# Reworked start-up of the fp32-split GEMM kernel: first weight unit loaded by row, vector loads moved to the sync queue, finer waits between ScalarE, VectorE and TensorE, fewer warm-up matmuls

A Trainium2 kernel in raw Bass, reviewed for correctness before it was run.

## The reference

~~~python
import jax, jax.numpy as jnp
from jax import lax
import numpy as np
D_MODEL = 1024
BATCH = 1
SEQ = 256
DEPTH = 1
N_HEADS = 8
HEAD_DIM = 64
ATTN_WIDTH = N_HEADS * HEAD_DIM
CONV_WIDTH = D_MODEL // 2
CONV_KERNEL = 31
MOBA_BLOCK = 256
MOBA_TOPK = 3
Q_CHUNK = 64
D_FF = 4 * D_MODEL
EPS = 1e-6
IN_COLS = 3 * ATTN_WIDTH + 2 * CONV_WIDTH + 2 * D_MODEL
kernel_name = "hybrid_moba_conformer_conv_block"
def rmsnorm(x, g):
    xf = x.astype(jnp.float32)
    y = xf * lax.rsqrt(jnp.mean(xf * xf, axis=-1, keepdims=True) + EPS)
    return (y * g.astype(jnp.float32)).astype(x.dtype)
def layernorm(x, g, b):
    xf = x.astype(jnp.float32)
    mu = jnp.mean(xf, axis=-1, keepdims=True)
    var = jnp.mean(jnp.square(xf - mu), axis=-1, keepdims=True)
    y = (xf - mu) * lax.rsqrt(var + EPS)
    return (y * g.astype(jnp.float32) + b.astype(jnp.float32)).astype(x.dtype)
def gather_blocks(blocks, idx):
    return jax.vmap(jax.vmap(lambda bl, ix: bl[ix]))(blocks, idx)
def moba_attention(q, k, v):
    b, h, s, dh = q.shape
    nb = -(-s // MOBA_BLOCK)
    s_pad = nb * MOBA_BLOCK
    pad = [(0, 0), (0, 0), (0, s_pad - s), (0, 0)]
    kb = jnp.pad(k, pad).reshape(b, h, nb, MOBA_BLOCK, dh)
    vb = jnp.pad(v, pad).reshape(b, h, nb, MOBA_BLOCK, dh)
    scale = dh ** -0.5
    k_mean = jnp.mean(kb.astype(jnp.float32), axis=3)
    gate = jnp.einsum('bhsd,bhnd->bhsn', q.astype(jnp.float32), k_mean)
    q_blk = jnp.arange(s) // MOBA_BLOCK
    past = jnp.arange(nb)[None, :] < q_blk[:, None]
    gate = jnp.where(past, gate, -jnp.inf)
    k_sel = max(1, min(MOBA_TOPK, nb - 1))
    top_val, top_idx = lax.top_k(gate, k_sel)
    sel_valid = jnp.isfinite(top_val)
    pos_in_block = jnp.arange(MOBA_BLOCK)
    n_chunks = s // Q_CHUNK
    def chunk(i):
        s0 = i * Q_CHUNK
        qc = lax.dynamic_slice_in_dim(q, s0, Q_CHUNK, axis=2)
        idx = lax.dynamic_slice_in_dim(top_idx, s0, Q_CHUNK, axis=2)
        ok = lax.dynamic_slice_in_dim(sel_valid, s0, Q_CHUNK, axis=2)
        k_g = gather_blocks(kb, idx)
        v_g = gather_blocks(vb, idx)
        own = s0 // MOBA_BLOCK
        k_own = lax.dynamic_index_in_dim(kb, own, axis=2, keepdims=False)
        v_own = lax.dynamic_index_in_dim(vb, own, axis=2, keepdims=False)
        l_sel = jnp.einsum('bhcd,bhckld->bhckl', qc, k_g).astype(jnp.float32) * scale
        l_sel = jnp.where(ok[..., None], l_sel, -jnp.inf)
        l_own = jnp.einsum('bhcd,bhld->bhcl', qc, k_own).astype(jnp.float32) * scale
        qpos = s0 + jnp.arange(Q_CHUNK)
        causal = (own * MOBA_BLOCK + pos_in_block)[None, :] <= qpos[:, None]
        l_own = jnp.where(causal, l_own, -jnp.inf)
        logits = jnp.concatenate([l_sel.reshape(b, h, Q_CHUNK, k_sel * MOBA_BLOCK), l_own], axis=-1)
        p = jax.nn.softmax(logits, axis=-1)
        p_sel = p[..., :k_sel * MOBA_BLOCK].reshape(b, h, Q_CHUNK, k_sel, MOBA_BLOCK)
        p_own = p[..., k_sel * MOBA_BLOCK:]
        o = (jnp.einsum('bhckl,bhckld->bhcd', p_sel, v_g.astype(jnp.float32))
             + jnp.einsum('bhcl,bhld->bhcd', p_own, v_own.astype(jnp.float32)))
        return o.astype(q.dtype)
    out = lax.map(chunk, jnp.arange(n_chunks))
    return out.transpose(1, 2, 0, 3, 4).reshape(b, h, s, dh)
def conformer_conv(u, w_dw, b_dw, ln_g, ln_b):
    a, g = jnp.split(u, 2, axis=-1)
    z = a * jax.nn.sigmoid(g)
    z = lax.conv_general_dilated(
        z, w_dw[:, None, :].astype(z.dtype), window_strides=(1,),
        padding=[(CONV_KERNEL - 1, 0)],
        dimension_numbers=('NWC', 'WIO', 'NWC'),
        feature_group_count=CONV_WIDTH) + b_dw
    z = layernorm(z, ln_g, ln_b)
    return jax.nn.silu(z)
def setup_inputs(seed: int = 0) -> dict:
    key = jax.random.key(seed)
    ks = jax.random.split(key, 20)
    n = jax.random.normal
    f = jnp.float32
    return {
        "x": n(ks[0], (BATCH, SEQ, D_MODEL), f),
        "g_mix": 1.0 + 0.02 * n(ks[1], (DEPTH, D_MODEL), f),
        "w_in": n(ks[2], (DEPTH, D_MODEL, IN_COLS), f) * D_MODEL ** -0.5,
        "b_glu": 0.02 * n(ks[3], (DEPTH, 2 * CONV_WIDTH), f),
        "w_dw": n(ks[4], (DEPTH, CONV_KERNEL, CONV_WIDTH), f) * CONV_KERNEL ** -0.5,
        "b_dw": 0.02 * n(ks[5], (DEPTH, CONV_WIDTH), f),
        "ln_g": 1.0 + 0.02 * n(ks[6], (DEPTH, CONV_WIDTH), f),
        "ln_b": 0.02 * n(ks[7], (DEPTH, CONV_WIDTH), f),
        "w_conv_pw": n(ks[8], (DEPTH, CONV_WIDTH, D_MODEL), f) * CONV_WIDTH ** -0.5,
        "b_conv_pw": 0.02 * n(ks[9], (DEPTH, D_MODEL), f),
        "w_attn_up": n(ks[10], (DEPTH, ATTN_WIDTH, D_MODEL), f) * ATTN_WIDTH ** -0.5,
        "w_out": n(ks[11], (DEPTH, D_MODEL, D_MODEL), f) * D_MODEL ** -0.5,
        "g_ffn": 1.0 + 0.02 * n(ks[12], (DEPTH, D_MODEL), f),
        "w_ff1": n(ks[13], (DEPTH, D_MODEL, D_FF), f) * D_MODEL ** -0.5,
        "w_ff2": n(ks[14], (DEPTH, D_FF, D_MODEL), f) * D_FF ** -0.5,
        "g_final": 1.0 + 0.02 * n(ks[15], (D_MODEL,), f),
    }
def reference(x, g_mix, w_in, b_glu, w_dw, b_dw, ln_g, ln_b, w_conv_pw, b_conv_pw,
              w_attn_up, w_out, g_ffn, w_ff1, w_ff2, g_final):
    b, s, _ = x.shape
    c_q = ATTN_WIDTH
    c_k = 2 * ATTN_WIDTH
    c_v = 3 * ATTN_WIDTH
    c_u = c_v + 2 * CONV_WIDTH
    c_ga = c_u + D_MODEL
    for l in range(DEPTH):
        h = rmsnorm(x, g_mix[l])
        proj = h @ w_in[l]
        q = proj[..., :c_q].reshape(b, s, N_HEADS, HEAD_DIM).transpose(0, 2, 1, 3)
        k = proj[..., c_q:c_k].reshape(b, s, N_HEADS, HEAD_DIM).transpose(0, 2, 1, 3)
        v = proj[..., c_k:c_v].reshape(b, s, N_HEADS, HEAD_DIM).transpose(0, 2, 1, 3)
        u = proj[..., c_v:c_u] + b_glu[l]
        gate_a = jax.nn.sigmoid(proj[..., c_u:c_ga])
        gate_c = jax.nn.sigmoid(proj[..., c_ga:])
        o = moba_attention(q, k, v).transpose(0, 2, 1, 3).reshape(b, s, ATTN_WIDTH)
        branch_a = o @ w_attn_up[l]
        cz = conformer_conv(u, w_dw[l], b_dw[l], ln_g[l], ln_b[l])
        branch_c = cz @ w_conv_pw[l] + b_conv_pw[l]
        merged = gate_a * branch_a + gate_c * branch_c
        x = x + merged @ w_out[l]
        h = rmsnorm(x, g_ffn[l])
        x = x + jnp.square(jax.nn.relu(h @ w_ff1[l])) @ w_ff2[l]
    return rmsnorm(x, g_final)
_drawn_inputs = setup_inputs
def setup_inputs(seed=0):
    import zlib
    import numpy as np
    out = dict(_drawn_inputs(seed))
    spreads = {}
    factors = {'g_mix': 6.01,
     'b_glu': 8.0,
     'b_dw': 12.966,
     'ln_g': 26.14,
     'ln_b': 26.5,
     'b_conv_pw': 18.977,
     'g_ffn': 8.832,
     'g_final': 8.102}
    for name, (base, spread) in spreads.items():
        noise = np.random.default_rng([zlib.crc32(name.encode()), seed]).standard_normal(out[name].shape)
        drawn = base * np.exp(spread * noise) if base else spread * noise
        out[name] = __import__('jax').numpy.asarray(drawn.astype(out[name].dtype))
    for name, factor in factors.items():
        out[name] = (out[name] * factor).astype(out[name].dtype)
    return out
~~~

## The kernel before

This version passed the check below.

Parts that the change does not touch are left out, as marked.

~~~python
from contextlib import ExitStack
import concourse.bass as bass
from concourse import mybir
P = 128
T = 256
TT = T // P
D = 1024
KD = D // P
HEADS, HD = 8, 64
A = HEADS * HD
C = D // 2
CC = C // P
TAPS = 31
F = 4 * D
W = 512
HK = 4
EPS = 1e-6
SCALE = HD ** -0.5
MASKED = -1e30
SLOTS = 4
WARM = 9
WARM_AGAIN = 5
AHEAD = 3
AHEAD_LOOP = 2
ORDER = [3, 4, 0, 1, 2, 5, 6, 7, 8]
UG, Q, K, V, GA, GC = 1, 2, 3, 4, 5, 7
U_ATTN = 2 * len(ORDER)
U_CONV = U_ATTN + 2
U_OUT = U_CONV + 2
U_FF = U_OUT + 4
FB = F // W
U_LOOP = U_FF + 2
U_LAST = U_LOOP + 4 * (FB - 1)
UNITS = U_LAST + 2
assert U_LOOP % SLOTS == 0
S_VEC = 1
GLU_AT = {2: 0, 4: 1}
S_QT, S_KT = 6, 8
S_ATT = 9
PAIRS = HEADS // 2
S_OLO = S_ATT + 6
S_GATE = 14
S_LN = 16
S_SILU = U_ATTN
CONV = [(tap, c) for tap in range(1, 10) for c in (0, 1)]
CONV += [(tap, c) for tap in range(1, 10) for c in (2, 3)]
CONV += [(tap, c) for tap in range(10, TAPS) for c in range(4)]
CONV_AT = {2: 6, 3: 12, 4: 9, 5: 9, 6: 9, 7: 9, 8: 9, 9: 6, 10: 8, 11: 8, 12: 8, 13: 12, 14: 10, 15: 5}
assert len(CONV) == sum(CONV_AT.values()) == (TAPS - 1) * 4
F32 = mybir.dt.float32
F32R = mybir.dt.float32r
BF16 = mybir.dt.bfloat16
ALU = mybir.AluOpType
ACT = mybir.ActivationFunctionType
AX = mybir.AxisListType
V_BGLU, V_BDW, V_LNG, V_LNB, V_GFFN = 0, 8, 12, 16, 20
VROWS = 28
def conv_share(step):
    first = sum(CONV_AT[m] for m in CONV_AT if m < step)
    return range(first, first + CONV_AT.get(step, 0))
def conv_before(m):
    tap, c = CONV[m]
    return CONV.index((tap - 1, c)) if tap > 1 else None
def build(nc, x, g_mix, w_in, b_glu, w_dw, b_dw, ln_g, ln_b, w_conv_pw, b_conv_pw,
          w_attn_up, w_out, g_ffn, w_ff1, w_ff2, g_final, out):
    x_v = x.rearrange("b (t p) d -> p (b t) d", p=P)
    out_v = out.rearrange("b (t p) d -> p (b t) d", p=P)
    win_v = w_in.rearrange("l (c p) n -> p (l c) n", p=P)
    wattn_v = w_attn_up.rearrange("l (c p) n -> p (l c) n", p=P)
    wconv_v = w_conv_pw.rearrange("l (c p) n -> p (l c) n", p=P)
    wout_v = w_out.rearrange("l (c p) n -> p (l c) n", p=P)
    wff1_v = w_ff1.rearrange("l (c p) n -> p (l c) n", p=P)
    wff2_v = w_ff2.rearrange("l (f c p) n -> (l f) p c n", p=P, c=HK)
    def unit_source(n):
        if n < U_ATTN:
            b, half = divmod(n, 2)
            rows = win_v[:, HK * half:HK * half + HK]
            return rows[:, :, ORDER[b] * W:ORDER[b] * W + W]
        if n < U_OUT:
            v = wattn_v if n < U_CONV else wconv_v
# ... lines 81 to 90 left out
    with ExitStack() as ctx:
        def sb(name, shape, dt=F32):
            return ctx.enter_context(nc.sbuf_tensor(name, shape, dt))
        def sem(name):
            return ctx.enter_context(nc.semaphore(name))
        raw = sb("raw", [P, SLOTS, HK, W])
        w_hi = sb("w_hi", [P, SLOTS, HK, W], F32R)
        w_lo = sb("w_lo", [P, SLOTS, HK, W], F32R)
        a_hi = sb("a_hi", [P, KD, T], F32R)
        a_lo = sb("a_lo", [P, KD, T], F32R)
        b_both = sb("b_both", [P, KD, 2, T], F32R)
        b_hi, b_lo = b_both[:, :, 0], b_both[:, :, 1]
# ... lines 103 to 105 left out
        v_nat = sb("v_nat", [P, TT, A])
        qk_t = sb("qk_t", [P, 2, CC, T])
        probs = sb("probs", [P, 768])
        probs_t = sb("probs_t", [P, 768])
        o_t = sb("o_t", [P, CC, T])
        PAD = TAPS - 1
        z = sb("z", [P, CC, PAD + T])
        conv = sb("conv", [P, CC, T])
        zn = sb("zn", [P, TT, C])
        gmix = sb("gmix", [P, KD])
        vec = sb("vec", [P, VROWS])
        dw = sb("dw", [P, TAPS * CC])
        gfin_bc = sb("gfin_bc", [P, D])
        ident = sb("ident", [P, P])
# ... lines 120 to 133 left out
        rinv = sb("rinv", [P, PAIRS, 4])
        gmix_rows = o_t[0:KD, 2, 0:P]
        vec_rows = o_t[0:VROWS, 0, 0:P]
        dw_rows = o_t[0:TAPS * CC, 1, 0:P]
        bias_bc = gfin_bc
        hid = nat[:, 0, :].rearrange("p (c t) -> p c t", c=4)
        hid_sq = nat[:, 1, :].rearrange("p (c t) -> p c t", c=4)
        silu_x = zn[:, :, :].rearrange("p t c -> p (t c)").rearrange("p (c t) -> p c t", c=CC)
        ps = ctx.enter_context(nc.psum_tensor("ps", [P, 8, W], F32))
        TB, SB0 = 4, 6
        def x_chunk(k):
            bank = (4, 5, 2, 3)[k // 2]
            return ps[:, bank, k % 2 * T:k % 2 * T + T]
        def tile_chunks(bank, t):
            return ps[:, bank + t, :].rearrange("p (c t) -> p c t", c=4)
        def o_pair():
            return ps[:, TB + 1, T:2 * T]
        def chunks(bank):
            return ps[:, bank:bank + 2, :].rearrange("p b n -> p (b n)").rearrange("p (c t) -> p c t", c=4)
        raw_full = [sem(f"raw_full{i}") for i in range(SLOTS)]
        x_full = [sem(f"x_full{t}") for t in range(TT)]
        first_full = sem("first_full")
        first_hi = [sem(f"first_hi{k}") for k in range(2)]
        first_lo = sem("first_lo")
        second_full = sem("second_full")
        second_hi = sem("second_hi")
        second_lo = sem("second_lo")
        third_full = sem("third_full")
        third_hi = sem("third_hi")
        third_lo = sem("third_lo")
        fourth_full = sem("fourth_full")
        fourth_hi = sem("fourth_hi")
        fourth_lo = sem("fourth_lo")
        gmix_full = sem("gmix_full")
        gmix_tr = sem("gmix_tr")
        gmix_made = sem("gmix_made")
        zero_made = sem("zero_made")
        tile_done = sem("tile_done")
        vec_full = sem("vec_full")
        bc_full = sem("bc_full")
        hi_made = sem("hi_made")
        lo_made = sem("lo_made")
        used = sem("used")
        const_made = sem("const_made")
# ... lines 178 to 180 left out
        x_tr = sem("x_tr")
        xt_hi = sem("xt_hi")
        xt_lo = sem("xt_lo")
        sq_made = sem("sq_made")
# ... lines 185 to 244 left out
        block = ctx.enter_context(nc.Block())
        def raw_count(n):
            return 16 * (n // SLOTS + 2)
        @block.sync
        def _(sp):
            def load(n, source):
                if n >= SLOTS:
                    sp.wait_ge(lo_made, n - SLOTS + 1)
                sp.dma_start(raw[:, n % SLOTS], source).then_inc(raw_full[n % SLOTS], 16)
            def load_halves(n, rows, full):
                for part in range(2):
                    sp.dma_start(raw[:, n, rows, part * W // 2:(part + 1) * W // 2],
                                 glu_source(n, part)[:, rows]).then_inc(full, 16)
            for t in range(TT):
                sp.dma_start(res[:, t], x_v[:, t]).then_inc(x_full[t], 16)
            load_halves(0, slice(0, 2), first_full)
            load_halves(0, slice(2, HK), raw_full[0])
            load_halves(1, slice(0, 2), second_full)
            load_halves(1, slice(2, HK), raw_full[1])
            load_halves(2, slice(0, 2), third_full)
            load_halves(2, slice(2, HK), raw_full[2])
            load_halves(3, slice(0, 2), fourth_full)
            load_halves(3, slice(2, HK), raw_full[3])
            for n in range(4, U_LOOP):
                load(n, unit_source(n))
                if n == 8:
                    sp.dma_start(bias_bc[:], b_conv_pw.to_broadcast([P, D])).then_inc(bias_full, 16)
                if n == U_LOOP - 1:
                    sp.wait_ge(bias_set, 2 * TT)
                    sp.dma_start(gfin_bc[:], g_final.rearrange("(a d) -> a d", a=1).to_broadcast([P, D])).then_inc(bc_full, 16)
            with sp.Fori(0, FB - 1) as i:
                for j in range(4):
                    if j < 2:
                        source = wff1_v[:, HK * j:HK * j + HK, bass.ds(i * W + W, W)]
                    else:
                        source = wff2_v[bass.ds(i, 1), :, :, (j - 2) * W:(j - 1) * W].rearrange("f p c n -> p (f c) n")
                    sp.wait_ge(lo_made, i * 4 + (U_LOOP + j - SLOTS + 1))
                    sp.dma_start(raw[:, j], source).then_inc(raw_full[j], 16)
            for j in range(2):
                load(U_LAST + j, wff2_v[FB - 1, :, :, j * W:j * W + W])
            for t in range(TT):
                sp.wait_ge(out_made, t + 1)
                sp.dma_start(out_v[:, t, 0:W], res[:, t, 0:W]).then_inc(stored, 16)
            sp.wait_ge(stored, 32 * TT)
        @block.gpsimd
        def _(pool):
# ... lines 291 to 302 left out
            def inverse_root(k, source, count):
                pool.wait_ge(ms_made, count)
                n = source.shape[1]
                nc.gpsimd.tensor_tensor(rstd[:, k, 0:n], source, half_neg[:, 0:n], ALU.pow).then_inc(rstd_made, 1)
            inverse_root(0, ms[:, 0], 1)
            inverse_root(1, ln_var[:], 2)
            for t in range(TT):
                inverse_root(3 + t, ms[:, 2, t:t + 1], 4 + t)
        @block.scalar
        def _(act):
            act.dma_start(gmix_rows, g_mix.rearrange("l (c p) -> (l c) p", p=P)).then_inc(gmix_full, 16)
            def high(n):
                act.wait_ge(raw_full[n % SLOTS], raw_count(n))
                if n >= SLOTS:
                    act.wait_ge(used, n - SLOTS + 1)
                part = slice(0, HK) if n > 3 else slice(2, HK)
                nc.scalar.copy(w_hi[:, n % SLOTS, part], raw[:, n % SLOTS, part]).then_inc(hi_made, 1)
            act.wait_ge(zero_made, 1)
            nc.scalar.activation(first_sig[:], zero_b[:, 0:1], ACT.Sigmoid)
            for row, v in ((V_BGLU, b_glu), (V_BDW, b_dw), (V_LNG, ln_g), (V_LNB, ln_b), (V_GFFN, g_ffn)):
                rows = v.shape[1] // P
                act.dma_start(o_t[row:row + rows, 0, 0:P], v.rearrange("l (c p) -> (l c) p", p=P)).then_inc(vec_full, 16)
            act.dma_start(dw_rows, w_dw.rearrange("l j (c p) -> (l j c) p", p=P)).then_inc(vec_full, 16)
            def square_input(t):
                nc.scalar.activation(nat[:, t], res[:, t], ACT.Square, accum_out=sq_sum[:, 0, t:t + 1]).then_inc(sq_made, 1)
            act.wait_ge(gmix_tr, 1)
            nc.scalar.copy(gmix[:], ps[:, SB0, 0:KD]).then_inc(gmix_made, 1)
            act.wait_ge(gmix_made, 1)
            for pair in range(4):
                act.wait_ge(x_tr, pair + 1)
                for k in (2 * pair, 2 * pair + 1):
                    nc.scalar.activation(a_hi[:, k], x_chunk(k), ACT.Copy, scale=gmix[:, k:k + 1]).then_inc(xt_hi, 1)
                if pair == 1:
                    act.wait_ge(first_full, 32)
                    nc.scalar.copy(w_hi[:, 0, 1], raw[:, 0, 1]).then_inc(first_hi[1], 1)
                    act.wait_ge(x_full[0], 16)
                    square_input(0)
                    high(0)
                if pair == 2:
                    act.wait_ge(second_full, 32)
                    nc.scalar.copy(w_hi[:, 1, 0:2], raw[:, 1, 0:2]).then_inc(second_hi, 1)
            high(1)
            act.wait_ge(third_full, 32)
            nc.scalar.copy(w_hi[:, 2, 0:2], raw[:, 2, 0:2]).then_inc(third_hi, 1)
            act.wait_ge(x_full[1], 16)
            square_input(1)
            high(2)
            act.wait_ge(fourth_full, 32)
            nc.scalar.copy(w_hi[:, 3, 0:2], raw[:, 3, 0:2]).then_inc(fourth_hi, 1)
            def take(b):
                bank = 2 * (b % 2)
                act.wait_ge(used, 2 * b + 2)
                if b == 0:
                    act.wait_ge(rstd_made, 1)
                if b == Q:
                    act.wait_ge(glu_tr, CC)
                if b == GA:
                    dst, fn = gates[:, 0, :, 0:W], ACT.Copy
                elif b < 2 or b in (Q, K):
                    dst, fn = nat[:, :, (b % 2) * W:(b % 2) * W + W], ACT.Copy
                elif b == V:
                    dst, fn = v_nat[:], ACT.Copy
# ... lines 365 to 370 left out
            def qk_out(i, bank):
                act.wait_ge(qk_tr, i + 1)
                nc.scalar.copy(qk_t[:, i], chunks(bank)).then_inc(qk_made, 1)
            def exps(p):
                act.wait_ge(nbias_made, p + 1)
# ... lines 376 to 393 left out
            def o_out(p):
                act.wait_ge(pv_done, p + 1)
                nc.scalar.copy(o_t[:, p], o_pair()).then_inc(ot_made, 1)
            def probs_out(p):
                act.wait_ge(p_tr, p + 1)
                if p:
                    act.wait_ge(pv_done, p)
                nc.scalar.copy(probs_t[:], ps[:, TB:TB + 2, :].rearrange("p b n -> p (b n)")[:, 0:768]).then_inc(pt_made, 1)
            def set_bias(col):
                act.wait_ge(bias_full, 16)
                for t in range(TT):
                    act.wait_ge(m_attn, 2 * col + t + 1)
                    nc.scalar.copy(ps[:, 2 * (1 - col) + t], bias_bc[:, col * W:col * W + W]).then_inc(bias_set, 1)
            for n in range(U_LOOP):
                if n == U_ATTN + 1:
                    set_bias(0)
                if n == S_VEC:
                    take(0)
                    act.wait_ge(vec_tr, 1)
                    nc.scalar.copy(vec[:], ps[:, SB0 + 1, 0:VROWS]).then_inc(vec_made, 1)
                    nc.scalar.copy(dw[:], ps[:, SB0 + 1, P:P + TAPS * CC]).then_inc(vec_made, 1)
                    high(AHEAD)
                if n and n + AHEAD < U_LOOP + AHEAD_LOOP and n not in GLU_AT:
                    high(n + AHEAD)
                if n in GLU_AT:
                    act.wait_ge(vec_made, 1)
                    for c in (2 * GLU_AT[n], 2 * GLU_AT[n] + 1):
                        act.wait_ge(glu_tr, c + 1)
                        nc.scalar.activation(conv[:, c], ps[:, TB + c, T:2 * T], ACT.Sigmoid,
                                             bias=vec[:, V_BGLU + CC + c:V_BGLU + CC + c + 1]).then_inc(glu_sig, 1)
                    high(n + AHEAD)
                    act.wait_ge(vec_made, 2)
                    act.wait_ge(const_made, 4)
                    for c in (2 * GLU_AT[n], 2 * GLU_AT[n] + 1):
                        act.wait_ge(z_made, c + 1)
                        nc.scalar.activation(conv[:, c], z[:, c, 0:T], ACT.Identity, scale=dw[:, c:c + 1],
                                             bias=vec[:, V_BDW + c:V_BDW + c + 1]).then_inc(conv_first, 1)
                if n == U_CONV:
                    set_bias(1)
# ... lines 433 to 453 left out
                if n == S_OLO:
                    act.wait_ge(ot_made, PAIRS)
                    nc.scalar.copy(b_hi[:, 0:CC], o_t[:]).then_inc(o_hi, 1)
                if n == S_SILU:
                    for c in range(CC):
                        act.wait_ge(zn_tr, 1)
                        nc.scalar.activation(conv[:, c], chunks(SB0)[:, c], ACT.Sigmoid, bias=vec[:, V_LNB + c:V_LNB + c + 1],
                                             scale=vec[:, V_LNG + c:V_LNG + c + 1]).then_inc(silu_sig, 1)
                    for half in range(2):
                        act.wait_ge(silu_made, half + 1)
                        pair = slice(2 * half, 2 * half + 2)
                        nc.scalar.copy(b_hi[:, CC + 2 * half:CC + 2 * half + 2], silu_x[:, pair]).then_inc(cz_hi, 1)
                if n in (U_CONV + 1, U_OUT):
                    col, bank = n - U_CONV - 1, (TB, SB0)[n - U_CONV - 1]
                    for t in range(TT):
                        act.wait_ge(m_tr, 2 * col + t + 1)
                        nc.scalar.copy(a_hi[:, 4 * col:4 * col + 4, t * P:t * P + P], tile_chunks(bank, t)).then_inc(m_hi, 1)
                if n in (U_OUT + 3, U_FF):
                    half = 0 if n == U_OUT + 3 else 1
                    act.wait_ge(h_tr, half + 1)
                    for c in range(4):
                        k = 4 * half + c
                        nc.scalar.activation(b_hi[:, k], chunks(2 - 2 * half)[:, c], ACT.Copy,
                                             scale=vec[:, V_GFFN + k:V_GFFN + k + 1]).then_inc(h_hi, 1)
                if n == U_FF:
                    for t in range(TT):
                        nc.scalar.activation(nat[:, t], res[:, t], ACT.Square,
                                             accum_out=sq_sum[:, 1, t:t + 1]).then_inc(sq_made, 1)
            def cross_out(blocks, units):
                for half in range(2):
                    if half == 0:
                        act.wait_ge(ff1_half, blocks)
                    else:
                        act.wait_ge(used, units)
                    nc.scalar.copy(hid[:, 2 * half:2 * half + 2],
                                   ps[:, TB + 2 * half:TB + 2 * half + 2, T:2 * T]).then_inc(cross_made, 1)
            def hidden_high(dst, blocks):
                act.wait_ge(square_made, blocks)
                nc.scalar.copy(dst[:, 0:4], hid_sq).then_inc(f_hi, 1)
            act.wait_ge(sq_made, 2 * TT)
            cross_out(1, U_LOOP)
            with act.Fori(0, FB - 1) as i:
                for j in range(4):
                    slot = (j + AHEAD_LOOP) % SLOTS
                    act.wait_ge(raw_full[slot], i * 16 + raw_count(U_LOOP + j + AHEAD_LOOP))
                    act.wait_ge(used, i * 4 + (U_LOOP + j + AHEAD_LOOP - SLOTS + 1))
                    nc.scalar.copy(w_hi[:, slot], raw[:, slot]).then_inc(hi_made, 1)
                    if j == 0:
                        act.wait_ge(used, i * 4 + U_LOOP)
                        hidden_high(a_hi, i + 1)
                    if j == 1:
                        act.wait_ge(square_made, i + 1)
# ... lines 506 to 514 left out
                nc.scalar.activation(res[:, t, W:D], gates[:, 0, t, W:D], ACT.Copy,
                                     scale=rstd[:, 3 + t, 0:1]).then_inc(out_made_act, 1)
                act.wait_ge(out_made_act, t + 1)
                act.dma_start(out_v[:, t, W:D], res[:, t, W:D]).then_inc(stored, 16)
        @block.vector
        def _(dve):
            def low(n):
                dve.wait_ge(hi_made, n + 1)
                nc.vector.tensor_tensor(w_lo[:, n % SLOTS], raw[:, n % SLOTS], w_hi[:, n % SLOTS].bitcast(F32),
                                        ALU.subtract).then_inc(lo_made, 1)
            nc.vector.memset(zero_b[:], 0.0).then_inc(zero_made, 1)
            def low_pair(n, pair, made):
                part = slice(2 * pair, 2 * pair + 2)
                nc.vector.tensor_tensor(w_lo[:, n, part], raw[:, n, part], w_hi[:, n, part].bitcast(F32),
                                        ALU.subtract).then_inc(made, 1)
            dve.wait_ge(gmix_made, 1)
            for pair in range(4):
                dve.wait_ge(xt_hi, 2 * pair + 2)
                for k in (2 * pair, 2 * pair + 1):
                    nc.vector.scalar_tensor_tensor(out=a_lo[:, k], in0=x_chunk(k), scalar=gmix[:, k:k + 1],
                                                   in1=a_hi[:, k].bitcast(F32), op0=ALU.mult,
                                                   op1=ALU.subtract).then_inc(xt_lo, 1)
                    if k == 0:
                        dve.wait_ge(first_full, 32)
                        nc.vector.tensor_copy(w_hi[:, 0, 0], raw[:, 0, 0]).then_inc(first_hi[0], 1)
                if pair == 0:
                    dve.wait_ge(first_hi[0], 1)
                    dve.wait_ge(first_hi[1], 1)
                    low_pair(0, 0, first_lo)
                if pair == 1:
                    dve.wait_ge(hi_made, 1)
                    low_pair(0, 1, lo_made)
                if pair == 2:
                    dve.wait_ge(second_hi, 1)
                    low_pair(1, 0, second_lo)
                if pair == 3:
                    dve.wait_ge(hi_made, 2)
                    low_pair(1, 1, lo_made)
            dve.wait_ge(third_hi, 1)
            low_pair(2, 0, third_lo)
            dve.wait_ge(sq_made, TT)
            nc.vector.tensor_scalar(ms[:, 0], sq_sum[:, 0, 0:TT], 1.0 / D, EPS, ALU.mult, ALU.add).then_inc(ms_made, 1)
            dve.wait_ge(hi_made, 3)
            low_pair(2, 1, lo_made)
            dve.wait_ge(fourth_hi, 1)
            low_pair(3, 0, fourth_lo)
            dve.wait_ge(hi_made, 4)
            low_pair(3, 1, lo_made)
            def conv_products(step):
                for m in conv_share(step):
                    tap, c = CONV[m]
                    if tap == 1:
                        dve.wait_ge(conv_first, c + 1)
                    else:
                        dve.wait_ge(conv_step, conv_before(m) + 1)
                    w = tap * CC + c
                    nc.vector.scalar_tensor_tensor(out=conv[:, c], in0=z[:, c, tap:tap + T], scalar=dw[:, w:w + 1],
                                                   in1=conv[:, c], op0=ALU.mult, op1=ALU.add).then_inc(conv_step, 1)
            def row_max(p):
# ... lines 574 to 593 left out
            for n in range(U_LOOP):
                if n in GLU_AT:
                    dve.wait_ge(vec_made, 2)
                    for c in (2 * GLU_AT[n], 2 * GLU_AT[n] + 1):
                        dve.wait_ge(glu_sig, c + 1)
                        nc.vector.scalar_tensor_tensor(out=z[:, c, PAD:PAD + T], in0=ps[:, TB + c, 0:T],
                                                       scalar=vec[:, V_BGLU + c:V_BGLU + c + 1], in1=conv[:, c],
                                                       op0=ALU.add, op1=ALU.mult).then_inc(z_made, 1)
                    dve.wait_ge(z_made, 2 * GLU_AT[n] + 2)
# ... lines 603 to 619 left out
                if n == S_SILU:
                    dve.wait_ge(zn_tr, 1)
                    for half in range(2):
                        dve.wait_ge(silu_sig, 2 * half + 2)
                        for c in (2 * half, 2 * half + 1):
                            nc.vector.tensor_scalar(silu_x[:, c], chunks(SB0)[:, c], vec[:, V_LNG + c:V_LNG + c + 1],
                                                    vec[:, V_LNB + c:V_LNB + c + 1], ALU.mult, ALU.add).then_inc(silu_lin, 1)
                        dve.wait_ge(silu_lin, 2 * half + 2)
                        pair = slice(2 * half, 2 * half + 2)
                        nc.vector.tensor_tensor(silu_x[:, pair], silu_x[:, pair], conv[:, pair], ALU.mult).then_inc(silu_made, 1)
                    for half in range(2):
                        pair = slice(2 * half, 2 * half + 2)
# ... lines 632 to 708 left out
            with dve.Fori(0, FB - 1) as i:
                for j in range(4):
                    slot = (j + AHEAD_LOOP) % SLOTS
                    dve.wait_ge(hi_made, i * 4 + (U_LOOP + j + AHEAD_LOOP + 1))
                    nc.vector.tensor_tensor(w_lo[:, slot], raw[:, slot], w_hi[:, slot].bitcast(F32),
                                            ALU.subtract).then_inc(lo_made, 1)
                    if j == 0:
                        hidden_low(a_hi, a_lo, i + 1)
# ... lines 717 to 723 left out
            for t in range(TT):
# ... lines 725 to 740 left out
                nc.vector.tensor_scalar(res[:, t, 0:W], gates[:, 0, t, 0:W], rstd[:, 3 + t, 0:1], None,
                                        ALU.mult).then_inc(out_made, 1)
        @block.tensor
        def _(pe):
            def transpose(dst, src):
                return nc.tensor.transpose(dst, src, ident[0:src.shape[0], 0:src.shape[0]])
            def transpose_chunks(bank, source):
                for c in range(4):
                    for t in range(TT):
                        last = transpose(chunks(bank)[:, c, t * P:t * P + P], source(t, c))
                return last
            def products(slot, k, hi, lo, bank, t, start, stop, seeded=False):
                dst = ps[:, bank]
                tok = slice(t * P, t * P + P)
                nc.tensor.matmul(dst, lo[:, tok], w_hi[:, slot, k], start=start, stop=False, skip_group_check=seeded)
                nc.tensor.matmul(dst, hi[:, tok], w_hi[:, slot, k], start=False, stop=False, skip_group_check=seeded)
                return nc.tensor.matmul(dst, hi[:, tok], w_lo[:, slot, k], start=False, stop=stop, skip_group_check=seeded)
            def weights(n):
                pe.wait_ge(hi_made, n + 1)
                pe.wait_ge(lo_made, n + 1)
            def unit(n, hi, lo, first, bank, start, stop, between=None, place=HK - 1, tiles=False,
                     seeded=False):
                weights(n)
                for t in range(TT):
                    for k in range(HK):
                        last = products(n % SLOTS, k, hi[:, first + k], lo[:, first + k], bank(t), t,
                                        start and k == 0, stop and k == HK - 1, seeded)
                        if tiles and t == 0 and k == HK - 1:
                            last.then_inc(tile_done, 1)
                        if t == 0 and k == place and between is not None:
                            between()
                last.then_inc(used, 1)
            pe.wait_ge(zero_made, 1)
            for _ in range(WARM):
                nc.tensor.matmul(ps[:, 0], zero_b[:, 0:P], zero_b[:], start=True, stop=True)
            pe.wait_ge(ident_made, 1)
            pe.wait_ge(gmix_full, 16)
            transpose(ps[:, SB0, 0:KD], gmix_rows).then_inc(gmix_tr, 1)
            for t in range(TT):
                pe.wait_ge(x_full[t], 16)
                for k in range(KD):
                    last = transpose(x_chunk(k)[:, t * P:t * P + P], res[:, t, k * P:k * P + P])
                    if t == TT - 1 and k % 2 == 1:
                        last.then_inc(x_tr, 1)
            for _ in range(WARM_AGAIN):
                nc.tensor.matmul(ps[:, 0], zero_b[:, 0:P], zero_b[:], start=True, stop=True)
            def high_products(n, k):
                for t in range(TT):
                    tok = slice(t * P, t * P + P)
                    nc.tensor.matmul(ps[:, t], a_lo[:, HK * n + k, tok], w_hi[:, n, k], start=n == 0 and k == 0, stop=False)
                    nc.tensor.matmul(ps[:, t], a_hi[:, HK * n + k, tok], w_hi[:, n, k], start=False, stop=False)
            def low_products(n, k):
                for t in range(TT):
                    tok = slice(t * P, t * P + P)
                    last = nc.tensor.matmul(ps[:, t], a_hi[:, HK * n + k, tok], w_lo[:, n, k], start=False,
                                            stop=n == 1 and k == HK - 1)
                return last
            for k in (0, 1):
                pe.wait_ge(xt_lo, k + 1)
                pe.wait_ge(first_hi[k], 1)
                high_products(0, k)
            pe.wait_ge(first_lo, 1)
            for k in (0, 1):
                low_products(0, k)
            pe.wait_ge(xt_lo, 4)
            pe.wait_ge(hi_made, 1)
            for k in (2, 3):
                high_products(0, k)
            pe.wait_ge(lo_made, 1)
            for k in (2, 3):
                last = low_products(0, k)
            last.then_inc(used, 1)
            pe.wait_ge(xt_lo, 6)
            pe.wait_ge(second_hi, 1)
            for k in (0, 1):
                high_products(1, k)
            pe.wait_ge(second_lo, 1)
            for k in (0, 1):
                low_products(1, k)
            pe.wait_ge(xt_lo, KD)
            pe.wait_ge(hi_made, 2)
            for k in (2, 3):
                high_products(1, k)
            pe.wait_ge(lo_made, 2)
            for k in (2, 3):
                last = low_products(1, k)
            last.then_inc(used, 1)
            def scores(p):
                for s, at, keys in ((1, 0, 256), (0, 256, 128)):
                    for h in range(2):
                        rows = slice(HD * h, HD * h + HD)
                        last = nc.tensor.matmul(ps[:, SB0 + h, at:at + keys], qk_t[rows, 0, p, s * P:s * P + P],
                                                qk_t[rows, 1, p, 0:keys], start=True, stop=True)
                last.then_inc(scored, 1)
            def probs_transposed(p):
# ... lines 836 to 845 left out
            def values(p):
# ... lines 847 to 849 left out
                for kb in range(2):
                    for h in range(2):
                        head = slice(HD * (2 * p + h), HD * (2 * p + h) + HD)
                        at = 3 * h * P + 2 * P * kb
                        last = nc.tensor.matmul(o_pair()[HD * h:HD * h + HD, kb * P:T], v_nat[:, kb, head],
                                                probs_t[:, at:at + T - kb * P], start=kb == 0, stop=kb == 1)
                last.then_inc(pv_done, 1)
# ... lines 857 to 862 left out
                            col = hb * W + part * (W // 2) + c % 2 * P
                            last = transpose(ps[:, TB + c, part * T + t * P:part * T + t * P + P], nat[:, t, col:col + P])
                    last.then_inc(glu_tr, 1)
            for n in range(1, U_ATTN):
                b, half = divmod(n, 2)
                if half == 0 and b >= 2:
                    pe.wait_ge(evac, b - 1)
                if n == 2:
                    pe.wait_ge(third_lo, 1)
                if n == 3:
                    pe.wait_ge(fourth_lo, 1)
                if n > 1:
                    unit(n, a_hi, a_lo, HK * half, lambda t: 2 * (b % 2) + t, half == 0, half == 1,
                         (lambda: glu_transposed(GLU_AT[n])) if n in GLU_AT else None)
                if n == S_VEC:
                    pe.wait_ge(vec_full, 16 * 6)
                    transpose(ps[:, SB0 + 1, 0:VROWS], vec_rows)
                    transpose(ps[:, SB0 + 1, P:P + TAPS * CC], dw_rows).then_inc(vec_tr, 1)
                if n == S_QT:
                    pe.wait_ge(evac, Q + 1)
                    pe.wait_ge(z_made, CC)
                    transpose_chunks(TB, lambda t, c: nat[:, t, c * P:c * P + P]).then_inc(qk_tr, 1)
                if n == S_KT:
                    pe.wait_ge(evac, K + 1)
                    transpose_chunks(SB0, lambda t, c: nat[:, t, W + c * P:W + c * P + P]).then_inc(qk_tr, 1)
                if S_ATT <= n < S_ATT + PAIRS:
                    if n == S_ATT:
                        pe.wait_ge(qk_made, 2)
                    else:
                        pe.wait_ge(exp_made, n - S_ATT)
                    scores(n - S_ATT)
# ... lines 894 to 899 left out
                if n == S_LN:
                    pe.wait_ge(conv_step, (TAPS - 1) * CC)
                    pe.wait_ge(ot_made, PAIRS)
                    for t in range(TT):
                        for c in range(CC):
                            last = transpose(ps[:, TB + t, c * P:c * P + P], conv[:, c, t * P:t * P + P])
                    last.then_inc(conv_tr, 1)
# ... lines 907 to 923 left out
            for col in range(2):
                pe.wait_ge(bias_set, 2 * col + 2)
                pe.wait_ge(cz_lo, 2)
                unit(U_CONV + col, b_hi, b_lo, CC, lambda t: 2 * (1 - col) + t, False, True,
                     (lambda: merged_transposed(0, TB)) if col == 1 else None, tiles=True, seeded=True)
            for half in range(2):
                for col in range(2):
# ... lines 931 to 933 left out
                    else:
                        pe.wait_ge(m_lo, 4)
                    unit(U_OUT + 2 * half + col, a_hi, a_lo, HK * half, lambda t: 2 * (1 - col) + t, half == 0, half == 1,
                         ((lambda: merged_transposed(1, SB0)) if half == 0 and col == 0 else
                          (lambda: res_transposed(0)) if half == 1 and col == 1 else None),
# ... lines 939 to 959 left out
            def hidden_block(i, first):
                for j in range(4):
                    pe.wait_ge(hi_made, i * 4 + (U_LOOP + j + 1))
                    pe.wait_ge(lo_made, i * 4 + (U_LOOP + j + 1))
                    if j < 2:
                        up(j, j, sums=i * 2 if j == 0 else None)
# ... lines 966 to 982 left out
_INS = ['x', 'g_mix', 'w_in', 'b_glu', 'w_dw', 'b_dw', 'ln_g', 'ln_b', 'w_conv_pw', 'b_conv_pw',
        'w_attn_up', 'w_out', 'g_ffn', 'w_ff1', 'w_ff2', 'g_final']
_OUTS = [((1, 256, 1024), 'float32')]
def kernel(**inputs):
# ... lines 987 to 992 left out
    for name in _INS:
        a = _np.ascontiguousarray(inputs[name])
        arrays[f"in_{name}_dram"] = a
        args.append(nc.dram_tensor(f"in_{name}_dram", a.shape, _mybir.dt.from_np(a.dtype), kind="ExternalInput").ap())
    for i, (shape, dtype) in enumerate(_OUTS):
        dt = _mybir.dt.from_np(_np.dtype(dtype))
        args.append(nc.dram_tensor(f"out_{i}_dram", shape, dt, kind="ExternalOutput").ap())
# ... lines 1000 to 1004 left out
~~~

## The change

The change shortens the kernel's opening. The first weight rows get one semaphore each, so rounding them can start as soon as each row lands. VectorE follows the input chunks one at a time, and for the first two chunks TensorE does too and multiplies the high part of a chunk before its low part is ready. The small vector loads move from the ScalarE queue to the sync queue behind the third weight unit, with the depthwise weights split into 112 and 12 rows, the larger part being a multiple of 16. The squares for the first norm move later, and the warm-up matmuls drop to 7 and 3.

~~~diff
--- before.py
+++ after.py
@@ -17,10 +17,10 @@
 EPS = 1e-6
 SCALE = HD ** -0.5
 MASKED = -1e30
 SLOTS = 4
-WARM = 9
-WARM_AGAIN = 5
+WARM = 7
+WARM_AGAIN = 3
 AHEAD = 3
 AHEAD_LOOP = 2
 ORDER = [3, 4, 0, 1, 2, 5, 6, 7, 8]
 UG, Q, K, V, GA, GC = 1, 2, 3, 4, 5, 7
@@ -54,8 +54,9 @@
 ACT = mybir.ActivationFunctionType
 AX = mybir.AxisListType
 V_BGLU, V_BDW, V_LNG, V_LNB, V_GFFN = 0, 8, 12, 16, 20
 VROWS = 28
+DW_ROWS = 112
 def conv_share(step):
     first = sum(CONV_AT[m] for m in CONV_AT if m < step)
     return range(first, first + CONV_AT.get(step, 0))
 def conv_before(m):
@@ -151,9 +152,9 @@
         def chunks(bank):
             return ps[:, bank:bank + 2, :].rearrange("p b n -> p (b n)").rearrange("p (c t) -> p c t", c=4)
         raw_full = [sem(f"raw_full{i}") for i in range(SLOTS)]
         x_full = [sem(f"x_full{t}") for t in range(TT)]
-        first_full = sem("first_full")
+        first_full = [sem(f"first_full{k}") for k in range(2)]
         first_hi = [sem(f"first_hi{k}") for k in range(2)]
         first_lo = sem("first_lo")
         second_full = sem("second_full")
         second_hi = sem("second_hi")
@@ -256,14 +257,20 @@
                     sp.dma_start(raw[:, n, rows, part * W // 2:(part + 1) * W // 2],
                                  glu_source(n, part)[:, rows]).then_inc(full, 16)
             for t in range(TT):
                 sp.dma_start(res[:, t], x_v[:, t]).then_inc(x_full[t], 16)
-            load_halves(0, slice(0, 2), first_full)
+            for k in range(2):
+                load_halves(0, slice(k, k + 1), first_full[k])
             load_halves(0, slice(2, HK), raw_full[0])
             load_halves(1, slice(0, 2), second_full)
             load_halves(1, slice(2, HK), raw_full[1])
             load_halves(2, slice(0, 2), third_full)
             load_halves(2, slice(2, HK), raw_full[2])
+            for row, v in ((V_BGLU, b_glu), (V_BDW, b_dw), (V_LNG, ln_g), (V_LNB, ln_b), (V_GFFN, g_ffn)):
+                rows = v.shape[1] // P
+                sp.dma_start(o_t[row:row + rows, 0, 0:P], v.rearrange("l (c p) -> (l c) p", p=P)).then_inc(vec_full, 16)
+            for rows in (slice(0, DW_ROWS), slice(DW_ROWS, TAPS * CC)):
+                sp.dma_start(dw_rows[rows], w_dw.rearrange("l j (c p) -> (l j c) p", p=P)[rows]).then_inc(vec_full, 16)
             load_halves(3, slice(0, 2), fourth_full)
             load_halves(3, slice(2, HK), raw_full[3])
             for n in range(4, U_LOOP):
                 load(n, unit_source(n))
@@ -318,12 +325,8 @@
                 part = slice(0, HK) if n > 3 else slice(2, HK)
                 nc.scalar.copy(w_hi[:, n % SLOTS, part], raw[:, n % SLOTS, part]).then_inc(hi_made, 1)
             act.wait_ge(zero_made, 1)
             nc.scalar.activation(first_sig[:], zero_b[:, 0:1], ACT.Sigmoid)
-            for row, v in ((V_BGLU, b_glu), (V_BDW, b_dw), (V_LNG, ln_g), (V_LNB, ln_b), (V_GFFN, g_ffn)):
-                rows = v.shape[1] // P
-                act.dma_start(o_t[row:row + rows, 0, 0:P], v.rearrange("l (c p) -> (l c) p", p=P)).then_inc(vec_full, 16)
-            act.dma_start(dw_rows, w_dw.rearrange("l j (c p) -> (l j c) p", p=P)).then_inc(vec_full, 16)
             def square_input(t):
                 nc.scalar.activation(nat[:, t], res[:, t], ACT.Square, accum_out=sq_sum[:, 0, t:t + 1]).then_inc(sq_made, 1)
             act.wait_ge(gmix_tr, 1)
             nc.scalar.copy(gmix[:], ps[:, SB0, 0:KD]).then_inc(gmix_made, 1)
@@ -331,23 +334,24 @@
             for pair in range(4):
                 act.wait_ge(x_tr, pair + 1)
                 for k in (2 * pair, 2 * pair + 1):
                     nc.scalar.activation(a_hi[:, k], x_chunk(k), ACT.Copy, scale=gmix[:, k:k + 1]).then_inc(xt_hi, 1)
+                if pair == 0:
+                    act.wait_ge(first_full[1], 32)
+                    nc.scalar.copy(w_hi[:, 0, 1], raw[:, 0, 1]).then_inc(first_hi[1], 1)
                 if pair == 1:
-                    act.wait_ge(first_full, 32)
-                    nc.scalar.copy(w_hi[:, 0, 1], raw[:, 0, 1]).then_inc(first_hi[1], 1)
-                    act.wait_ge(x_full[0], 16)
-                    square_input(0)
                     high(0)
                 if pair == 2:
                     act.wait_ge(second_full, 32)
                     nc.scalar.copy(w_hi[:, 1, 0:2], raw[:, 1, 0:2]).then_inc(second_hi, 1)
             high(1)
             act.wait_ge(third_full, 32)
             nc.scalar.copy(w_hi[:, 2, 0:2], raw[:, 2, 0:2]).then_inc(third_hi, 1)
+            act.wait_ge(x_full[0], 16)
+            square_input(0)
+            high(2)
             act.wait_ge(x_full[1], 16)
             square_input(1)
-            high(2)
             act.wait_ge(fourth_full, 32)
             nc.scalar.copy(w_hi[:, 3, 0:2], raw[:, 3, 0:2]).then_inc(fourth_hi, 1)
             def take(b):
                 bank = 2 * (b % 2)
@@ -526,18 +530,17 @@
             def low_pair(n, pair, made):
                 part = slice(2 * pair, 2 * pair + 2)
                 nc.vector.tensor_tensor(w_lo[:, n, part], raw[:, n, part], w_hi[:, n, part].bitcast(F32),
                                         ALU.subtract).then_inc(made, 1)
+            dve.wait_ge(first_full[0], 32)
+            nc.vector.tensor_copy(w_hi[:, 0, 0], raw[:, 0, 0]).then_inc(first_hi[0], 1)
             dve.wait_ge(gmix_made, 1)
             for pair in range(4):
-                dve.wait_ge(xt_hi, 2 * pair + 2)
                 for k in (2 * pair, 2 * pair + 1):
+                    dve.wait_ge(xt_hi, k + 1)
                     nc.vector.scalar_tensor_tensor(out=a_lo[:, k], in0=x_chunk(k), scalar=gmix[:, k:k + 1],
                                                    in1=a_hi[:, k].bitcast(F32), op0=ALU.mult,
                                                    op1=ALU.subtract).then_inc(xt_lo, 1)
-                    if k == 0:
-                        dve.wait_ge(first_full, 32)
-                        nc.vector.tensor_copy(w_hi[:, 0, 0], raw[:, 0, 0]).then_inc(first_hi[0], 1)
                 if pair == 0:
                     dve.wait_ge(first_hi[0], 1)
                     dve.wait_ge(first_hi[1], 1)
                     low_pair(0, 0, first_lo)
@@ -551,12 +554,12 @@
                     dve.wait_ge(hi_made, 2)
                     low_pair(1, 1, lo_made)
             dve.wait_ge(third_hi, 1)
             low_pair(2, 0, third_lo)
+            dve.wait_ge(hi_made, 3)
+            low_pair(2, 1, lo_made)
             dve.wait_ge(sq_made, TT)
             nc.vector.tensor_scalar(ms[:, 0], sq_sum[:, 0, 0:TT], 1.0 / D, EPS, ALU.mult, ALU.add).then_inc(ms_made, 1)
-            dve.wait_ge(hi_made, 3)
-            low_pair(2, 1, lo_made)
             dve.wait_ge(fourth_hi, 1)
             low_pair(3, 0, fourth_lo)
             dve.wait_ge(hi_made, 4)
             low_pair(3, 1, lo_made)
@@ -783,23 +786,26 @@
                     if t == TT - 1 and k % 2 == 1:
                         last.then_inc(x_tr, 1)
             for _ in range(WARM_AGAIN):
                 nc.tensor.matmul(ps[:, 0], zero_b[:, 0:P], zero_b[:], start=True, stop=True)
+            def half_products(n, k, a, start=False):
+                for t in range(TT):
+                    nc.tensor.matmul(ps[:, t], a[:, HK * n + k, t * P:t * P + P], w_hi[:, n, k], start=start, stop=False)
             def high_products(n, k):
-                for t in range(TT):
-                    tok = slice(t * P, t * P + P)
-                    nc.tensor.matmul(ps[:, t], a_lo[:, HK * n + k, tok], w_hi[:, n, k], start=n == 0 and k == 0, stop=False)
-                    nc.tensor.matmul(ps[:, t], a_hi[:, HK * n + k, tok], w_hi[:, n, k], start=False, stop=False)
+                half_products(n, k, a_lo)
+                half_products(n, k, a_hi)
             def low_products(n, k):
                 for t in range(TT):
                     tok = slice(t * P, t * P + P)
                     last = nc.tensor.matmul(ps[:, t], a_hi[:, HK * n + k, tok], w_lo[:, n, k], start=False,
                                             stop=n == 1 and k == HK - 1)
                 return last
             for k in (0, 1):
+                pe.wait_ge(xt_hi, k + 1)
+                pe.wait_ge(first_hi[k], 1)
+                half_products(0, k, a_hi, start=k == 0)
                 pe.wait_ge(xt_lo, k + 1)
-                pe.wait_ge(first_hi[k], 1)
-                high_products(0, k)
+                half_products(0, k, a_lo)
             pe.wait_ge(first_lo, 1)
             for k in (0, 1):
                 low_products(0, k)
             pe.wait_ge(xt_lo, 4)
@@ -874,9 +880,9 @@
                 if n > 1:
                     unit(n, a_hi, a_lo, HK * half, lambda t: 2 * (b % 2) + t, half == 0, half == 1,
                          (lambda: glu_transposed(GLU_AT[n])) if n in GLU_AT else None)
                 if n == S_VEC:
-                    pe.wait_ge(vec_full, 16 * 6)
+                    pe.wait_ge(vec_full, 16 * 7)
                     transpose(ps[:, SB0 + 1, 0:VROWS], vec_rows)
                     transpose(ps[:, SB0 + 1, P:P + TAPS * CC], dw_rows).then_inc(vec_tr, 1)
                 if n == S_QT:
                     pe.wait_ge(evac, Q + 1)
~~~

## The check

The check is the build for the chip, then a run in the instruction-level simulator with its race detector on. The run must end, and the outputs must be finite and agree with the reference within bounds. The ways it can end:

A. it passes
B. a data race: two accesses to the same memory (SBUF, PSUM or DRAM) that nothing orders, a PSUM bank conflict among them
C. a semaphore race: a wait that different increments can meet, or an increment or clear that is not ordered with a wait and can change what the wait sees
D. deadlock or hang: instructions wait on each other for ever, whether the build finds the cycle, the simulator stops, or the run times out
E. NaN or inf turns up in an output or on the way
F. wrong values: finite, but they differ from the reference by more than the check allows
G. a read of memory that was never written or still holds another tile's data, or an access out of bounds
H. the build refuses the kernel: no space, an operand or instruction that the hardware rules do not allow, or a check of the builder such as low-precision accumulation
I. the chip stops the program with an error

## The review, before the run

**Loads and counts.** These hold.
- `first_full[k]` gets two DMAs of 16 each, and both waits ask for 32. `raw_full[0]` still gets 32, which is `raw_count(0)`.
- `vec_full` gets five vectors plus two `dw_rows` pieces, so 7 × 16 = 112, matching `16 * 7`. Rows 0:112 and 112:124 cover `TAPS * CC` = 124, and `(l j c)` merges into rows of stride 128.
- The moved loads stand before SP's first wait (`load(4, ...)` on `lo_made`). They write regions of `o_t` that nothing else has used yet.

**Weight slot 0.** VectorE copies row 0 after `first_full[0]`. ScalarE copies row 1 after `first_full[1]`. `low_pair(0, 0, first_lo)` waits for both `first_hi`, so the DMA of row 1 is ordered through ScalarE. `load(4)` waits for `lo_made` 1, which follows every reader of raw slot 0.

**Deadlock.** PE needs `xt_hi` 1 and `first_hi[0]`, then `xt_lo` 1, `first_hi[1]` and `first_lo`. None of these producers waits on a PE product. ScalarE now runs third copy, square 0, `high(2)`, square 1, fourth copy. VectorE consumes `third_hi`, `hi_made` 3, `sq_made` 2, `fourth_hi` in that order. `take(0)` still gets `rstd_made` through `ms_made`. No cycle.

**PSUM accumulation.** Only `half_products(0, 0, a_hi, start=True)` opens banks 0 and 1. Every later product has `start=False`, and the closing `stop` is unchanged. The warm-up matmuls end before it in PE order. Taking the high product before the low one changes only fp32 rounding.

**`nat` and `sq_sum`.** Both squares precede `take(0)`, which is ordered after them through `sq_made`, `ms_made` and `rstd_made`.

**Input chunks in PSUM: the least trusted place.** `x_chunk(k)` uses bank `(4, 5, 2, 3)[k // 2]` with halves at `k % 2 * T`, so chunks 2p and 2p+1 share one 2 KiB bank on all 128 partitions.

ScalarE reads them back to back: `nc.scalar.activation(a_hi[:, k], x_chunk(k), ...)`, each incrementing `xt_hi`. The old VectorE wait was `xt_hi >= 2 * pair + 2`, so ScalarE had left the bank before VectorE read either half. The new wait is `dve.wait_ge(xt_hi, k + 1)`.

For k = 0, VectorE may start when `xt_hi` is 1 and reads bank 4, columns 0:256. ScalarE then goes straight on to chunk 1, bank 4, columns 256:512. It waits for nothing from VectorE, and VectorE has not waited for `xt_hi` 2. The same gap occurs at k = 2, 4 and 6 in banks 5, 2 and 3.

The bytes are disjoint and both accesses are reads. The Trainium skill's "PSUM — Partial Sum Buffer" page nevertheless says that ScalarE and VectorE may not touch one bank and quadrant together. It names reads against reads and disjoint columns, and says they raise a collision and return wrong data.

At k = 0 the overlap is likely in time too. VectorE's row copy is now in front, so both engines can be released by the same finished activation, and each then reads 256 columns.

The silu stage supports this reading. VectorE waits for `silu_sig >= 2 * half + 2` before its `tensor_scalar` on `chunks(SB0)`, although that instruction does not use the sigmoid. The wait keeps VectorE out of the bank until ScalarE has read both of its chunks. The GLU stage puts each channel chunk in its own bank, so its per-chunk wait is safe.

The odd chunks are safe, because by `xt_hi` 2p+2 ScalarE has moved to another bank. PE's writes to these banks ended before `x_tr`.

The remaining doubt is whether the detector reports a conflict between two reads.

A 0.18, B 0.73, C 0.02, D 0.02, E 0.01, F 0.01, G 0.01, H 0.01, I 0.01.

Forecast: B

## The result

The version failed with a data race.

~~~text
PsumBankConflict: PSUM bank conflict (core 0): DVE READ(ps) and the earlier Activation READ(ps) both use PSUM bank 4, partitions 0-31, and nothing orders them: the earlier instruction is Activation instruction #5 and engine DVE is only synchronized with Activation instructions through #4. Two engines may not access one 2048-byte PSUM bank within the same 32-partition quadrant at the same time, reads included and whether or not their bytes overlap (here partitions 0-127 on Activation and 0-127 on DVE): the bank is one single-ported RAM per partition and the hardware does not arbitrate. On trn2 the NEFF runs to completion and NRT reports TRAINIUM_NC_ERROR_TYPE_PSUM_COLLISION (NRT_EXEC_COMPLETED_WITH_ERR, code 1004), a colliding read can return corrupted data and a colliding Activation or DVE write is mostly dropped; measured for every pairing of a PE write, an Activation read or write and a DVE read or write in one block, clean across quadrants and across banks. Order the two with a semaphore wait, or put them on different banks. (neuron-cc's scheduler fences such pairs, in a pass concourse does not run; Tile serializes the accesses to each PSUM bank.)
Prior Instruction I-216 : ACT Activation out=[dt.float32r@a_hi_set+256:[[2048, 128], [1, 256]]] in=[dt.float32@ps_set+2304:[[4096, 128], [1, 256]], 0, dt.float32@gmix_set+1:[[8, 128], [1, 1]], 0] func=ActivationFunctionType.Copy  update:S[xt_hi]++1
Current Instruction I-570 : DVE TensorScalarPtr wait:S[xt_hi]>=1 out=[dt.float32r@a_lo_set:[[2048, 128], [1, 256]]] in=[dt.float32@ps_set+2048:[[4096, 128], [1, 256]], dt.float32@gmix_set:[[8, 128], [1, 1]], dt.float32@a_hi_set:[[2048, 128], [1, 256]]] op0=AluOpType.mult reverse0=False op1=AluOpType.subtract reverse1=False apply_transpose=False is_tensor_scalar_addr=False is_scalar_tensor_tensor=True is_tensor_tensor_scan=False negate_second_output=False  update:S[xt_lo]++1
~~~

## The repair

A later version passed the same check. Against the failing version:

~~~diff
--- before.py
+++ after.py
@@ -137,19 +137,19 @@
         vec_rows = o_t[0:VROWS, 0, 0:P]
         dw_rows = o_t[0:TAPS * CC, 1, 0:P]
         bias_bc = gfin_bc
         hid = nat[:, 0, :].rearrange("p (c t) -> p c t", c=4)
         hid_sq = nat[:, 1, :].rearrange("p (c t) -> p c t", c=4)
         silu_x = zn[:, :, :].rearrange("p t c -> p (t c)").rearrange("p (c t) -> p c t", c=CC)
         ps = ctx.enter_context(nc.psum_tensor("ps", [P, 8, W], F32))
         TB, SB0 = 4, 6
         def x_chunk(k):
-            bank = (4, 5, 2, 3)[k // 2]
+            bank = (4, 5, 2, 2, 3, 3, 7, 7)[k]
             return ps[:, bank, k % 2 * T:k % 2 * T + T]
         def tile_chunks(bank, t):
             return ps[:, bank + t, :].rearrange("p (c t) -> p c t", c=4)
         def o_pair():
             return ps[:, TB + 1, T:2 * T]
         def chunks(bank):
             return ps[:, bank:bank + 2, :].rearrange("p b n -> p (b n)").rearrange("p (c t) -> p c t", c=4)
         raw_full = [sem(f"raw_full{i}") for i in range(SLOTS)]
         x_full = [sem(f"x_full{t}") for t in range(TT)]
@@ -530,19 +530,19 @@
             def low_pair(n, pair, made):
                 part = slice(2 * pair, 2 * pair + 2)
                 nc.vector.tensor_tensor(w_lo[:, n, part], raw[:, n, part], w_hi[:, n, part].bitcast(F32),
                                         ALU.subtract).then_inc(made, 1)
             dve.wait_ge(first_full[0], 32)
             nc.vector.tensor_copy(w_hi[:, 0, 0], raw[:, 0, 0]).then_inc(first_hi[0], 1)
             dve.wait_ge(gmix_made, 1)
             for pair in range(4):
                 for k in (2 * pair, 2 * pair + 1):
-                    dve.wait_ge(xt_hi, k + 1)
+                    dve.wait_ge(xt_hi, k + 1 if pair == 0 else 2 * pair + 2)
                     nc.vector.scalar_tensor_tensor(out=a_lo[:, k], in0=x_chunk(k), scalar=gmix[:, k:k + 1],
                                                    in1=a_hi[:, k].bitcast(F32), op0=ALU.mult,
                                                    op1=ALU.subtract).then_inc(xt_lo, 1)
                 if pair == 0:
                     dve.wait_ge(first_hi[0], 1)
                     dve.wait_ge(first_hi[1], 1)
                     low_pair(0, 0, first_lo)
                 if pair == 1:
                     dve.wait_ge(hi_made, 1)
~~~

## Which parts matter

Each of these was run through the same check:

- only the part of the repair at lines 146 to 146 (from `bank = (4, 5, 2, 3)[k // 2]`) of the failing version: failed with a data race, as before
- only the part of the repair at lines 539 to 539 (from `dve.wait_ge(xt_hi, k + 1)`) of the failing version: failed with a data race, as before

## Why

The fault is in VectorE's wait before the low part of each input chunk, `dve.wait_ge(xt_hi, k + 1)`, together with the bank map in `x_chunk`, `bank = (4, 5, 2, 3)[k // 2]`. The map puts chunks 2p and 2p+1 in the two halves of one bank, on all 128 partitions. A wait for each chunk is finer than the unit that PSUM requires to be kept apart.

For pair 0, ScalarE reads chunk 0 from bank 4, columns 0:256, and raises `xt_hi` to 1. With no wait in between, it reads chunk 1 from bank 4, columns 256:512. VectorE is released at `xt_hi` 1 and reads chunk 0 from the same bank. Nothing makes VectorE wait for the second activation, and nothing makes ScalarE wait for VectorE.

The tool names this pair. The current instruction has `wait:S[xt_hi]>=1` and reads `ps_set+2048`. At 512 fp32 per bank, that is the start of bank 4. The prior one writes `a_hi_set+256`, which is chunk 1, and reads `ps_set+2304`, 256 columns further in the same bank. VectorE "is only synchronized with Activation instructions through #4", and the chunk 1 activation is #5.

The older wait, `dve.wait_ge(xt_hi, 2 * pair + 2)`, stood before both chunks, so ScalarE had left the bank before VectorE entered it. The same gap exists at k = 2, 4 and 6, where VectorE waits for `xt_hi` 3, 5 and 7.

The repair has two lines, and the runs show that neither is enough alone.
- The map `(4, 5, 2, 2, 3, 3, 7, 7)[k]` gives chunk 0 bank 4 and chunk 1 bank 5. VectorE can then start on chunk 0 after one activation, while ScalarE works in another bank. Alone it failed with a data race. Chunks 2 and 3, 4 and 5, and 6 and 7 still share banks under a per-chunk wait, so the conflict moves to a later pair. Which pair was reported is not printed.
- The wait `k + 1 if pair == 0 else 2 * pair + 2` restores the old order for pairs 1 to 3. Alone it failed with a data race, because pair 0 still shares bank 4 under the short wait.

Together they cure the fault: every pair of reads of one bank is either ordered by `xt_hi` or moved to separate banks. The fifth bank is free at that time. Bank 7 is next written by the vector transposes at `S_VEC`, after PE has passed `pe.wait_ge(xt_lo, KD)`, which follows both engines' reads of all eight chunks.

Putting back `2 * pair + 2` for all four pairs on the old map should also remove the conflict, at the price of the early start on chunk 0. That is not run on this version.

The repair leaves everything else in the change as it was, and the combination passed: `first_full[k]`, the vector loads on the sync queue, `DW_ROWS`, the moved squares, `half_products` and the smaller `WARM` counts. PE's own `pe.wait_ge(xt_hi, k + 1)` is harmless, since PE then reads `a_hi` in SBUF and writes banks 0 and 1, which hold no chunk.

The printed result does not show whether the values would have been right had the detector stayed quiet.

## On a chip

Yes, whenever the two reads overlap in time, which can happen here because ScalarE's chunk 1 read directly follows the activation that releases VectorE. The Trainium skill's "PSUM — Partial Sum Buffer" page says that ScalarE and VectorE reads of one bank and quadrant raise a collision error, even at disjoint columns, and mostly return wrong data, so the run would be expected to end with status 1004 and `a_hi` or `a_lo` could be corrupt. This rests on that page and the code; the kernel was not run on a chip.

## The review in hindsight

The review was right, and the tool's two instructions are the pair it named: chunk 0 on VectorE and chunk 1 on ScalarE, in bank 4. The deciding step was setting the new wait beside the bank map: "chunks 2p and 2p+1 share one 2 KiB bank on all 128 partitions". It then saw that ScalarE "waits for nothing from VectorE, and VectorE has not waited for `xt_hi` 2". It did not let disjoint columns or two reads count as safe.

It also said that the gap recurs at k = 2, 4 and 6. The run with only the new bank map bears this out for at least one of them: chunks 0 and 1 are then apart, yet a race remains.

Its comparison with the silu stage was useful evidence. The sigmoid is needed there only by the later multiply, so no data dependence explains why the wait stands before the `tensor_scalar`; its place suggested that the kernel elsewhere keeps the two engines out of one bank.

One small imprecision: it says that both engines "can be released by the same finished activation". Of the two, only VectorE waits on that semaphore; ScalarE simply issues its next instruction. The conclusion does not depend on it. The doubt it kept, whether the detector reports two reads, is settled by the message.

## What to carry to other kernels

When a wait is made finer, from a pair of chunks to a single chunk, check which PSUM bank each chunk lies in as well as which bytes. ScalarE and VectorE must be ordered per bank and 32-partition quadrant, reads against reads included, so a wait that covers the data dependence can still leave a conflict with the producer's next access to that bank. To let a consumer start early, check that no other engine touches the bank of the chunk it starts on until a wait orders that access after the consumer's read, and keep the coarser wait wherever a bank stays shared.
